# A change to a kernel

A Trainium2 kernel in raw Bass. Each change is traced through the code before it is run; then its result is given, and at the end why.

## The inputs

From the reference program:

~~~python
D_MODEL = 1024
BATCH = 1
SEQ = 256
DEPTH = 1
A_HEADS = 8
A_HEAD_DIM = 64
A_WIDTH = A_HEADS * A_HEAD_DIM
MOBA_BLOCK = 256
MOBA_TOPK = 3
MOBA_Q_CHUNK = 32
REL_BUCKETS = 32
REL_MAX_DIST = 128
B_HEADS = 8
B_HEAD_DIM = 64
B_WIDTH = B_HEADS * B_HEAD_DIM
DECAY_LORA = 64
AAA_LORA = 64
GATE_LORA = 160
GN_EPS = 64e-5
COL_A = 3 * A_WIDTH
COL_B = 3 * B_WIDTH + DECAY_LORA + AAA_LORA + GATE_LORA
COL_G = 2 * D_MODEL
TOTAL_IN = COL_A + COL_B + COL_G
PEER_HEADS = 8
PEER_NKEYS = 128
PEER_EXPERTS = PEER_NKEYS * PEER_NKEYS
PEER_TOPK = 16
PEER_QDIM = 256
PEER_HALF = PEER_QDIM // 2
PEER_CHUNK = 128
RMS_EPS = 1e-6
NEG = -1e30
kernel_name = 'moba_rwkv7_peer_hybrid'
_drawn_inputs = setup_inputs
def setup_inputs(seed: int = 0) -> dict:
    key = jax.random.key(seed)
    ks = jax.random.split(key, 26)
    f32 = jnp.float32
    L = DEPTH
    def nrm(k, shape, scale):
        return jax.random.normal(k, shape, f32) * scale
    ratio = jnp.arange(B_WIDTH, dtype=f32) / (B_WIDTH - 1)
    return {
        'x': nrm(ks[0], (BATCH, SEQ, D_MODEL), 1.0),
        'norm1_g': 1.0 + nrm(ks[1], (L, D_MODEL), 0.02),
        'w_in': nrm(ks[2], (L, D_MODEL, TOTAL_IN), D_MODEL ** -0.5),
        'rwkv_mu': jax.random.uniform(ks[3], (L, COL_B), f32),
        'w0': (-6.5 + 5.0 * ratio ** 0.85)[None, :] + nrm(ks[4], (L, B_WIDTH), 0.1),
        'w_lora_up': nrm(ks[5], (L, DECAY_LORA, B_WIDTH), 0.1),
        'a0': nrm(ks[6], (L, B_WIDTH), 0.1),
        'a_lora_up': nrm(ks[7], (L, AAA_LORA, B_WIDTH), AAA_LORA ** -0.5),
        'g_lora_up': nrm(ks[8], (L, GATE_LORA, B_WIDTH), GATE_LORA ** -0.5),
        'k_k': 0.85 + nrm(ks[9], (L, B_WIDTH), 0.05),
        'k_a': 1.0 + nrm(ks[10], (L, B_WIDTH), 0.05),
        'r_k': nrm(ks[11], (L, B_HEADS, B_HEAD_DIM), 0.1),
        'lnx_g': 1.0 + nrm(ks[12], (L, B_WIDTH), 0.02),
        'lnx_b': nrm(ks[13], (L, B_WIDTH), 0.02),
        'w_proj_a': nrm(ks[14], (L, A_WIDTH, D_MODEL), A_WIDTH ** -0.5),
        'w_proj_b': nrm(ks[15], (L, B_WIDTH, D_MODEL), B_WIDTH ** -0.5),
        'w_out': nrm(ks[16], (L, D_MODEL, D_MODEL), D_MODEL ** -0.5),
        'norm2_g': 1.0 + nrm(ks[17], (L, D_MODEL), 0.02),
        'peer_wq': nrm(ks[18], (L, D_MODEL, PEER_HEADS * PEER_QDIM), D_MODEL ** -0.5),
        'peer_subkeys': nrm(ks[19], (L, PEER_HEADS, 2, PEER_NKEYS, PEER_HALF), PEER_HALF ** -0.5),
        'peer_u': nrm(ks[20], (L, PEER_EXPERTS, D_MODEL), D_MODEL ** -0.5),
        'peer_v': nrm(ks[21], (L, PEER_EXPERTS, D_MODEL), 0.5),
        'rel_bias': nrm(ks[22], (A_HEADS, REL_BUCKETS), 0.5),
        'normf_g': 1.0 + nrm(ks[23], (D_MODEL,), 0.02),
    }
def setup_inputs(seed=0):
    import zlib
    import numpy as np
    out = dict(_drawn_inputs(seed))
    spreads = {}
    factors = {'lnx_g': 2.976, 'lnx_b': 2.873, 'normf_g': 2.902}
    for name, (base, spread) in spreads.items():
        noise = np.random.default_rng([zlib.crc32(name.encode()), seed]).standard_normal(out[name].shape)
        drawn = base * np.exp(spread * noise) if base else spread * noise
        out[name] = jnp.asarray(drawn.astype(out[name].dtype))
    for name, factor in factors.items():
        out[name] = (out[name] * factor).astype(out[name].dtype)
    return out
~~~

## The kernel

This version passes the check below. Parts that the changes do not touch are left out, as marked.

~~~python
import math
from contextlib import ExitStack
import concourse.bass as bass
from concourse import mybir
F32 = mybir.dt.float32
F32R = mybir.dt.float32r
F16 = mybir.dt.float16
U32 = mybir.dt.uint32
ALU = mybir.AluOpType
ACT = mybir.ActivationFunctionType
AX_X = mybir.AxisListType.X
P = 128
T = 256
# ... lines 14 to 18 left out
W = HEADS * HD
CT = W // P
# ... lines 21 to 25 left out
GATE_AT = [10, 12, 14] + list(range(30, 43))
U_QKV = 18
# ... lines 28 to 34 stand in the diff
LO_QUERY = 3
RMS_EPS = 1e-6
# ... lines 37 to 63 left out
def block_program(nc, x_t, w_in, w_proj, w_out, w_q, u_t, u_rows, v_t, vecs, gain_row, lora_wa, lora_g, rel_bias_t, bucket_onehot,
                  consts, subkeys_t, out):
    with ExitStack() as ctx:
        def sb(name, shape, dt=F32):
            return ctx.enter_context(nc.sbuf_tensor(name, shape, dt))
        def sem(name):
            return ctx.enter_context(nc.semaphore(name))
        arena_at = -(-nc.sbuf_base // 32) * 32
        arena = sb("arena", [P, P * T])
        xT = sb("xT", [P, KT, T])
        xb_at = -(-nc.sbuf_base // 32) * 32
        xb = sb("xb", [P, KT, 2, T], F32R)
        xh, xl = xb[:, :, 0, :], xb[:, :, 1, :]
# ... lines 77 to 114 left out
        PS = ctx.enter_context(nc.psum_tensor("PS", [P, 8, 512], F32))
# ... lines 116 to 119 left out
        blk = con[:, C_BLK:C_BLK + P]
# ... lines 121 to 138 left out
        def gate(m):
            if m < 4:
                return early_gates[:, m, :]
            if m < 7:
                return con[:, (C_M4 + T, C_M4 + 2 * T, C_NM1)[m - 4]:][:, 0:T]
            return area(3072 + T * (m - 7), T) if m < 10 else late_gates[:, m - 10, :]
        ob = nc.alloc_sbuf_tensor_at("ob", [P, 2, KT, T], F32R, offset=arena_at + 4 * 4096)
        oh, ol = ob[:, 0], ob[:, 1]
        R0 = 8192
# ... lines 148 to 160 left out
        mixw, mixg = area(R0 + 21504, 256, 1, T), area(R0 + 21760, 512, 2, T)
        kB, vB, rB = area(R0 + 16384, 1024, CT, T), area(R0 + 17408, 1024, CT, T), area(R0 + 18432, 1024, CT, T)
        mix = [mixw[:, 0, :]] + [kB[:, c, :] for c in range(CT)] + [mixg[:, c, :] for c in range(2)]
        mix += [rB[:, c, :] for c in range(CT)] + [vB[:, c, :] for c in range(CT)]
        rowsb = area(R0 + 1024, 512)
        relb = area(R0 + 1536, 8)
        lwa = area(R0 + 22528, 512)
        lg0 = area(R0 + 23040, 512)
        lg1 = area(R0 + 23552, 512)
        bonehot = area(R0 + 24064, 512)
        def slot(n):
            return area(R0 + 1024 * n, 1024, CT, T)
        gB, bonus, bh, kh, vtok = slot(0), slot(1), slot(4), slot(5), area(R0 + 6144, 1024, NT, W)
        KR = area(R0 + 2048, 2048, CT, 2, T)
        tokk = area(R0 + 7168, 512)
        tokb = area(R0 + 7680, 512)
        lw, aB = slot(8), slot(9)
        Lz = area(R0 + 10240, CT * 257, CT, 257)
        scan_ones, mids = PS[:, 3, T:2 * T], PS[:, 3, 0:20].rearrange("p (c n) -> p c n", n=5)
        fall_0 = area(R0 + 11524, 8, CT, NT)
        kk, k2 = area(R0 + 13324, 1024, CT, T), area(R0 + 14348, 1024, CT, T)
# ... lines 182 to 187 stand in the diff
        VT = [area(R0 + 19456, 512, 8, HD), area(R0 + 20480, 512, 8, HD)]
        P1, VA = area(R0 + 21504, 512, 8, HD), area(R0 + 22016, 512, 8, HD)
        Gs = area(R0 + 22528, 512)
        nSK = area(R0 + 23040, 1024, 2, 512)
# ... lines 192 to 197 stand in the diff
        row_tokens = area(P * TD + 3 * D + 2 * P, KT * TG, KT, TG)
        repeated = [xrep[:], area(P * TD + 4 * D, D)]
# ... lines 200 to 202 left out
        S = area(22528, 4096, 2, 16, P)
# ... lines 204 to 238 left out
        hi_made = sem("hi_made")
        lo_dve = sem("lo_made_by_vector")
        lo_pool = sem("lo_made_by_gpsimd")
# ... lines 242 to 252 stand in the diff
        xh_made, xl_dve, xl_pool = sem("xh_made"), sem("xl_made_by_vector"), sem("xl_made_by_gpsimd")
        inv_made, root_made = sem("inverse_made"), sem("root_made")
        kk_root, gn_root, kk_ps, kk_made = sem("kk_root"), sem("gn_root"), sem("kk_sums"), sem("kk_made")
        keep_made, mix_half, gates_bulk = sem("keep_made"), sem("mix_half"), sem("gates_bulk")
        eps_made, osq_made, on_made, oh_made = (sem("eps_made"), sem("o_squared"),
# ... lines 258 to 267 left out
        rkv_made, bon_ps, tok_ps, tok_sb = sem("rkv_made"), sem("bonus_ps"), sem("tok_ps"), sem("tok_sb")
# ... lines 269 to 273 left out
        kept = sem("unchanged_columns_kept")
        p1_act = sem("p1_copied_by_scalar")
# ... lines 276 to 281 stand in the diff
        qh_made, ql_made, h_kept, sums_made = (sem("query_high_made"), sem("query_low_made"), sem("h_kept"),
                                               sem("square_sums_made"))
# ... lines 284 to 291 left out
        halves_in, right_u, halves_u = (sem("halves_of_in_units_summed"),
# ... lines 293 to 308 left out
        def unit_bank(g):
            if g in MIX_AT:
                return MIX_AT.index(g) % 3
            return g % 2 if g >= U_QKV else 3
        def copied(g):
            return 2 + g + 1 - len([u for u in MIX_AT + list(range(26, 30)) if u <= g])
# ... lines 315 to 331 left out
        def _(sp):
            def load(src, j):
                sp.dma_start(raw[:, j, :], src).then_inc(landed[j], 16)
            for q in (0, 2, 3):
                sp.dma_start(xT[:, 2 * q:2 * q + 2, :], x_t[:, 2 * q:2 * q + 2, :]).then_inc(x_in[q], 16)
# ... lines 337 to 344 left out
            for g in range(RAW, U_PROJ):
                sp.wait_ge(unit_done, g - 3)
# ... lines 347 to 357 left out
            for g in range(U_PROJ, U_OUT):
                sp.wait_ge(unit_done, g - 3)
                load(w_proj[g - U_PROJ], g % 4)
            for g in range(U_OUT, U_Q):
                sp.wait_ge(unit_done, g - 3)
                load(w_out[g - U_OUT], g % 4)
            for g in range(U_Q, U_U):
                sp.wait_ge(unit_done, g - 3)
# ... lines 366 to 369 left out
            def load_expert(i, j):
                sp.wait_ge(unit_done, 4 * i + (U_U + j - 3))
# ... lines 372 to 401 left out
            for j in range(RAW):
                sp.wait_ge(unit_done, U_V + j - 3)
# ... lines 404 to 408 left out
            with sp.Fori(1, NKEYS // 8) as i:
                for j in range(2 * RAW):
                    sp.wait_ge(unit_done, 8 * i + (U_V + j - 7))
# ... lines 412 to 417 left out
        def _(pe):
# ... lines 419 to 423 left out
            def splits_ready(g, lo_sem, lo_count):
                pe.wait_ge(hi_made, g + 1)
                pe.wait_ge(lo_sem, lo_count)
            def product(ps, s, mh, ml, k0=0, k1=KT, tile_ready=None):
                for k in range(k0, k1):
                    if tile_ready:
                        tile_ready(k)
                    c = slice(P * k, P * k + P)
                    mm(ps, hi[:, s, c], mh[:, k, :], start=(k == k0), stop=False)
                    mm(ps, hi[:, s, c], ml[:, k, :], start=False, stop=False)
                    last = mm(ps, lo[:, s, c], mh[:, k, :], start=False, stop=(k == k1 - 1))
                return last
            def wide_product(bank, s, both, low_ready, tile_ready=None):
                for k in range(KT):
                    if tile_ready:
                        tile_ready(k)
                    mm(PS[:, bank, :], hi[:, s, P * k:P * k + P], both[:, k].rearrange("p s t -> p (s t)"), start=(k == 0),
                       stop=False, skip_group_check=True)
                pe.wait_ge(lo_pool, low_ready)
                for k in range(KT):
                    last = mm(PS[:, bank, 0:T], lo[:, s, P * k:P * k + P], both[:, k, 0, :], start=False, stop=(k == KT - 1),
                              skip_group_check=True)
                return last
# ... lines 447 to 461 left out
            pe.sem_inc(act_evac, 2)
            pe.sem_inc(hot_ps, 2)
            pe.wait_ge(ones_made, 2)
            for _ in range(16):
                mm(PS[:, 3, 0:224], warm[:, 0:P], warm[:, 0:224], start=True, stop=True)
            for q in range(4):
                pe.wait_ge(sq_dve, q + 1)
                for k in (2 * q, 2 * q + 1):
                    last = mm(PS[:, 7, 0:T], ones, sq[:, k, :], start=(k == 0), stop=(k == KT - 1))
            last.then_inc(ss_ps, 1)
            def low_last(g):
                pe.wait_ge(hi_made, g + 1)
# ... lines 474 to 482 left out
                else:
                    pe.wait_ge(lo_pool, g + 1 - LO_FIRST)
                for k in range(KT):
                    last = mm(PS[:, g, 0:T], lo[:, g, P * k:P * k + P], uh[:, k, :], start=False, stop=(k == KT - 1))
                last.then_inc(unit_done, 1)
# ... lines 488 to 490 left out
            def low_weights_last(g, mh, ml, tile_ready=None):
# ... lines 492 to 498 left out
                pe.wait_ge(lo_pool, g + 1 - LO_FIRST)
# ... lines 500 to 502 left out
            def in_unit(g, tile_ready=None):
                pe.wait_ge(hi_made, g + 1)
                before = [p for p in range(g) if unit_bank(p) == unit_bank(g) and p not in range(26, 30)]
                if before and before[-1] in WIDE:
                    pe.wait_ge(halves_in, WIDE.index(before[-1]) + 1)
                elif before and before[-1] in MIX_AT:
                    pe.wait_ge(mix_made, MIX_AT.index(before[-1]) + 1)
                elif before:
                    pe.wait_ge(act_evac, copied(before[-1]))
                if g == GATE_AT[0]:
                    pe.wait_ge(mid_made, 1)
                if g in WIDE:
                    wide_product(unit_bank(g), g % 4, xb, g + 1 - LO_FIRST).then_inc(unit_done, 1)
                elif g < PLAIN_UNITS:
                    low_weights_last(g, uh, ul).then_inc(unit_done, 1)
                else:
                    low_weights_last(g, xh, xl, tile_ready).then_inc(unit_done, 1)
# ... lines 520 to 529 left out
            for c in range(CT):
                col, o = slice(P * c, P * c + P), slice(T * (c % 2), T * (c % 2) + T)
                b = 3 + 2 * (c // 2)
                mm(PS[:, b, o], lwa[0:LORA, col], mixw[0:LORA, 0, :], start=True, stop=True)
                last = mm(PS[:, b + 1, o], lwa[LORA:P, col], mixw[LORA:P, 0, :], start=True, stop=True)
                if c % 2:
# ... lines 536 to 541 stand in the diff
                              stop=True)
                    if c % 2:
                        last.then_inc(done, 1)
# ... lines 545 to 548 left out
            head_sums(KK_BANKS, tmp, kk_ps)
# ... lines 550 to 556 left out
                if c % 2:
                    last.then_inc(g_lor_ps, 1)
# ... lines 559 to 567 stand in the diff
                for c in range(CT):
                    o, tokens = PS[:, bank, P * c:P * c + P], src[:, c, P * n:P * n + P]
# ... lines 570 to 572 left out
            for k in range(0, 16, 2):
# ... lines 574 to 583 left out
                if k % 4 == 2:
                    units(U_QKV + CT + k // 4)
            pe.wait_ge(tok_sb, 4)
            def value_unit(g):
                splits_ready(g, lo_pool, g + 1 - LO_FIRST)
                for k in (2 * (g - 26), 2 * (g - 26) + 1):
                    c = slice(W * (k % 2), W * (k % 2) + W)
                    for n in range(NT):
                        o, t = PS[:, 2 + n, :], slice(P * n, P * n + P)
                        mm(o, xh[:, k, t], hi[:, g % 4, c], start=(k == 0), stop=False)
                        mm(o, xl[:, k, t], hi[:, g % 4, c], start=False, stop=False)
                        last = mm(o, xh[:, k, t], lo[:, g % 4, c], start=False, stop=(k == KT - 1))
                last.then_inc(unit_done, 1)
# ... lines 597 to 603 stand in the diff
                if h == 3:
                    pe.wait_ge(xt_dve, 1)
# ... lines 606 to 612 left out
            def level_blocks(s):
                for m in (2 * (s % 4), 2 * (s % 4) + 1):
                    for d in range(2):
                        yield m, half_rows(d), 1 - d if s >= STEPS - 4 else d
# ... lines 617 to 679 left out
            for n in range(NT):
# ... lines 681 to 690 left out
                for c in range(CT):
                    for h in range(2):
                        right = slice(W // 2 * h + HD * c, W // 2 * h + HD * c + HD)
                        mm(PS[half_rows(h), 4, right], WT[half_rows(h), 4 * n + c, :], Gs[half_rows(h), right], start=True, stop=True)
                for c in range(CT):
                    for h in range(2):
                        right = slice(W // 2 * h + HD * c, W // 2 * h + HD * c + HD)
# ... lines 698 to 735 left out
            for h in range(HEADS):
                b, c = HD * (h % 2), h // 2
                o = PS[b:b + HD, 2 + c // 2, T * (c % 2):T * (c % 2) + T]
                mm(o, vtokA[:, 0, HD * h:HD * h + HD], PT01[:, h, :], start=True, stop=False)
# ... lines 740 to 747 stand in the diff
            pe.wait_ge(ob_made, 2)
            for g in range(U_PROJ, U_OUT):
                k = g - U_PROJ
                splits_ready(g, lo_pool, g + 1 - LO_FIRST)
                if k == 2:
                    pe.wait_ge(act_evac, 2 + evacs)
                if k >= 4:
                    pe.wait_ge(y_made, k - 3)
                product(PS[:, PROJ_BANKS[k % 4], 0:T], g % 4, oh, ol, 0, 4)
# ... lines 757 to 769 stand in the diff
                late = 1 if first and j == 0 else 0
                for k in range(KT - late):
                    if tile_ready:
                        tile_ready(k)
                    mm(both_out, hi[:, w, P * k:P * k + P], ob[:, :, k, :], start=(k == 0), stop=False, skip_group_check=True)
                if first and j == 0:
                    pe.wait_ge(lo_dve, LO_FIRST + 1)
                elif first:
                    pe.wait_ge(lo_pool, U_Q - LO_FIRST + j)
                else:
                    pe.wait_ge(lo_dve, 4 * i + (U_Q + j + 1 + LO_DVE_Q))
                for k in range(KT):
                    if late and k == KT - 1:
                        tile_ready(k)
# ... lines 784 to 786 left out
                last.then_inc(unit_done, 1)
            pe.wait_ge(act_evac, ACT_IN + 2)
# ... lines 789 to 819 left out
            def expert_unit(i, j, tile_ready=None):
                pe.wait_ge(hi_made, 4 * i + (U_U + j + 1))
# ... lines 822 to 827 left out
                pe.wait_ge(lo_pool, 4 * i + (LO_POOL_IN + j + 1))
# ... lines 829 to 831 left out
                last.then_inc(unit_done, 1)
# ... lines 833 to 857 left out
            with pe.Fori(1, PICKS_AT + 1) as i:
                for j in range(4):
                    pe.wait_ge(act_evac, 4 * i + (evacs + 2 + j - 3))
# ... lines 861 to 866 left out
            with pe.Fori(PICKS_AT + 1, FIRST // 4) as i:
                for j in range(4):
                    pe.wait_ge(act_evac, 4 * i + (evacs + 2 + j - 3))
                    expert_unit(i, j)
            pe.wait_ge(picks_sb, 3)
            for j in range(4):
                pe.wait_ge(act_evac, evacs + 2 + FIRST + j - 3)
# ... lines 874 to 893 left out
            def value_ready(i, j):
                pe.wait_ge(hi_made, 8 * i + (U_V + j + 1))
# ... lines 896 to 957 left out
        def _(act):
            def make_hi(G, j):
                act.wait_ge(landed[j], 16 * G + 16)
                nc.scalar.copy(hi[:, j, :], raw[:, j, :]).then_inc(hi_made, 1)
# ... lines 962 to 966 left out
            def operand_high(n, k0=0, k1=KT):
                for k in range(k0, k1):
                    act.wait_ge(scaled, KT * n + (k if n else k | 1) + 1)
                    tokens = slice(0, TD) if n else slice(0, T)
                    nc.scalar.copy(joined[:, k, tokens], normed(n, k)[:, tokens]).then_inc(xh_made, 1)
            nc.scalar.dma_start(vec[:, 0:NVEC], vecs).then_inc(vec_in, 16)
            nc.scalar.dma_start(xT[:, 2:4, :], x_t[:, 2:4, :]).then_inc(x_in[1], 16)
            nc.scalar.preload_act_table(ACT.Sqrt)
            act.wait_ge(vec_in, 16)
# ... lines 976 to 981 left out
            act.wait_ge(ss_ps, 1)
# ... lines 983 to 987 left out
            nc.scalar.copy(PS[:, 7, 0:T], x_rms).then_inc(x_inv_made, 1)
            def finished(g):
# ... lines 990 to 994 left out
                else:
                    act.wait_ge(unit_done, g + 1)
# ... lines 997 to 1001 left out
            def evac(*gs):
                for g in gs:
                    c = (g - U_QKV) % CT
                    if g < U_QKV + CT:
                        nc.scalar.copy(query_reversed(qA[:, c, :]), finished(g).rearrange("p (n t) -> p n t", t=P)
                                       ).then_inc(act_evac, 1)
                    else:
                        nc.scalar.copy(kA[:, c, :], finished(g)).then_inc(act_evac, 1)
            def gate_evac(*gs):
                for g in gs:
                    nc.scalar.activation(gate(GATE_AT.index(g)), finished(g), ACT.Sigmoid).then_inc(act_evac, 1)
            def gate_copy(*gs):
                for g in gs:
                    nc.scalar.copy(gate(GATE_AT.index(g)), finished(g)).then_inc(act_evac, 1)
# ... lines 1016 to 1026 left out
            nc.scalar.copy(rowsb[0:HEADS, :], PS[0:HEADS, 3, :]).then_inc(rows_sb, 1)
# ... lines 1028 to 1050 left out
            for b in range(2):
                act.wait_ge(g_lor_ps, b + 1)
                nc.scalar.copy(gB[:, 2 * b:2 * b + 2, :].rearrange("p a b -> p (a b)"), PS[:, 4 + b, :]).then_inc(lor_g, 1)
# ... lines 1054 to 1080 left out
            gate_copy(14)
            falling(2, 3)
# ... lines 1083 to 1088 stand in the diff
                nc.scalar.copy(dst, PS[:, (6, 7, 2, 3)[n], :]).then_inc(tok_sb, 1)
            evac(*range(22, 26))
            act.wait_ge(mat_sb, 16)
            nc.scalar.copy(PS[:, 5, 0:4 * HD], con[:, C_NM1:C_NM1 + 4 * HD]).then_inc(masks_ps, 1)
            for g in range(26, 31):
                hi_ahead(g, 0, 0)
            act.wait_ge(unit_done, 30)
            for n in range(NT):
                nc.scalar.copy(vtokA[:, n, :], PS[:, 2 + n, :]).then_inc(vA_sb, 1)
# ... lines 1098 to 1102 left out
            def first_copied(s):
                act.wait_ge(p1_ps, s + 1)
                nc.scalar.copy(P1[:, pairs(s % 4), :], level_bank(s % 4)).then_inc(p1_act, 1)
            for h in range(4):
                exponential(h, 0)
            for s in range(STEPS):
                act.wait_ge(flip_ps, s + 1)
                nc.scalar.copy(W8[:, pairs(s % 4), :], level_bank(s % 4)).then_inc(flip_sb, 1)
                if s > STEPS - 8:
                    first_copied(s - 1)
                elif 1 <= s < 5:
# ... lines 1114 to 1125 left out
            def p_columns(*heads):
                for h in heads:
                    act.wait_ge(pt_ps, h + 1)
                    nc.scalar.copy(PT01[:, h, :], PS[:, 6 + h % 2, 0:T]).then_inc(pt_sb, 1)
                    nc.scalar.copy(PT2[:, h, :], PS[:, 6 + h % 2, T:T + P]).then_inc(pt_sb, 1)
# ... lines 1131 to 1143 left out
            act.wait_ge(act_evac, copied(30))
            nc.scalar.activation(early_gates[:], early_gates[:], ACT.Sigmoid).then_inc(gates_bulk, 1)
            act.wait_ge(o_ps, 1)
# ... lines 1147 to 1152 stand in the diff
            for b in range(2):
                act.wait_ge(var_ps, b + 1)
# ... lines 1155 to 1157 left out
            def output_high(b):
                act.wait_ge(on_made, b + 1)
                nc.scalar.copy(oh[:, 4 + 2 * b:6 + 2 * b, :].rearrange("p a b -> p (a b)"), PS[:, 6 + b, :]
                               ).then_inc(oh_made, 1)
            gate_copy(37, 38, 39)
            output_high(0)
# ... lines 1164 to 1170 stand in the diff
                if k + 1 < KT:
                    hi_ahead(g + 1, 0, 0)
                act.wait_ge(ysum_made, k + 1)
                nc.scalar.copy(xh[:, k, :], PS[:, PROJ_BANKS[k % 4], 0:T]).then_inc(yh_made, 1)
            for g in range(U_OUT, U_Q):
                k = g - U_OUT
                hi_ahead(g, 0, 0)
                h = PS[:, OUT_BANKS[k % 4], 0:T]
                act.wait_ge(h_made, k + 1)
                nc.scalar.activation(oh[:, k, :], h, ACT.Copy, scale=vec[:, V_N2 + k:V_N2 + k + 1]).then_inc(qh_made, 1)
                nc.scalar.copy(xT[:, k, :], h).then_inc(h_kept, 1)
            def query_evac(i, j, cast=True):
                if cast:
                    hi_ahead(U_Q, i, j)
                act.wait_ge(unit_done, 4 * i + (U_Q + j + 1))
                nc.scalar.copy(qT[:, 4 * i + j, :], PS[:, j, T:2 * T]).then_inc(act_evac, 1)
# ... lines 1187 to 1196 left out
            nc.scalar.copy(row_tokens, xn[:, :, TD:T]).then_inc(row_tokens_made, 1)
# ... lines 1198 to 1207 left out
            def right_copy(i, j):
                act.wait_ge(unit_done, 4 * i + (U_U + j + 1))
                nc.scalar.copy(coef[:, 4 * i + j, :], PS[:, U_BANKS[j], TD:2 * TD]).then_inc(right_u, 1)
            def first_half_gelu(i, j):
                act.wait_ge(halves_u, 4 * i + (j + 1))
                nc.scalar.activation(area(0, P * TD)[:, bass.ds(4 * TD * i + TD * j, TD)], PS[:, U_BANKS[j % 4], 0:TD],
                                     ACT.Gelu).then_inc(act_evac, 1)
# ... lines 1215 to 1256 left out
            def value_hi(i, j):
                arrival, before = value_landing(j % 8)
                act.wait_ge(arrival, 16 * (i + j // 8) + 16 * before + 16)
                nc.scalar.copy(hi[:, (U_V + j) % 4, :], value_raw(j % 8)).then_inc(hi_made, 1)
            def second_right_copy(i, j, last=False):
# ... lines 1262 to 1265 left out
                act.wait_ge(unit_done, 4 * i + (U_U + FIRST + j + 1))
                nc.scalar.copy(right2[:, j % 2, :], PS[:, U_BANKS[j], TD:2 * TD]).then_inc(right_u, 1)
            def second_half_gelu(i, j):
                act.wait_ge(halves_u, 4 * i + (FIRST + j + 1))
                h = PS[:, U_BANKS[j % 4], 0:TD]
                nc.scalar.activation(h, h, ACT.Gelu).then_inc(act_evac, 1)
# ... lines 1272 to 1284 left out
            for n in range(4 * final - 8, 4 * final):
# ... lines 1286 to 1289 left out
                if n == SECOND:
                    act.wait_ge(gates_used, SECOND + 2)
                    for u in range(2):
                        nc.scalar.copy(coef_slot(u)[:, 0:TD], coef[:, u, :]).then_inc(gh_made, 1)
            early_dots, late_dots = COLUMNS[1], COLUMNS[0]
            def make_gh(i, j):
                act.wait_ge(unit_done, 4 * i + (U_V + j - 3))
                nc.scalar.copy(coef_slot(4 + j)[:, 0:TD], coef[:, 4 * i + j, :]).then_inc(gh_made, 1)
# ... lines 1298 to 1350 left out
        def _(pool):
            def make_lo(base, i, j):
                pool.wait_ge(hi_made, 4 * i + (base + j + 1))
                w = (base + j) % 4
                nc.gpsimd.tensor_tensor(lo[:, w, :], raw[:, w, :], hi[:, w, :].bitcast(F32),
                                        ALU.subtract).then_inc(lo_pool, 1)
            def operand_low():
                for k in range(XL_POOL):
                    pool.wait_ge(xh_made, KT + k + 1)
                    nc.gpsimd.tensor_tensor(joined[:, k, TD:2 * TD], xn[:, k, 0:TD], joined[:, k, 0:TD].bitcast(F32),
                                            ALU.subtract).then_inc(xl_pool, 1)
# ... lines 1362 to 1411 left out
        def _(dve):
            steps = [0]
            def link(ins):
                steps[0] += 1
                ins.then_inc(dve_step, 1)
                dve.wait_ge(dve_step, steps[0])
            V = nc.vector
            def make_lo(base, i, j):
                w = (base + j) % 4
                dve.wait_ge(hi_made, 4 * i + (base + j + 1))
                V.tensor_tensor(lo[:, w, :], raw[:, w, :], hi[:, w, :].bitcast(F32),
                                ALU.subtract).then_inc(lo_dve, 1)
            def per_channel(a):
                return vec[:, a:a + 1]
            def rms_inverse(dst, src, inv):
                link(V.tensor_scalar(dst, src, 1.0 / D, RMS_EPS, ALU.mult, ALU.add))
                V.reciprocal(dst, dst).then_inc(inv, 1)
            def rms_scale(n, gain, bank, k0=0, k1=KT):
                if n:
                    dve.wait_ge(rms_ps, 1)
                for k in range(k0, k1):
                    V.scalar_tensor_tensor(out=normed(n, k), in0=xT[:, k, :], scalar=per_channel(gain + k),
                                           in1=PS[:, bank, 0:T], op0=ALU.mult, op1=ALU.mult).then_inc(scaled, 1)
            def operand_low(n, k0, k1):
                for k in range(k0, k1):
                    dve.wait_ge(xh_made, KT * n + (k if n else k | 1) + 1)
                    cols = TD if n else T
                    V.tensor_tensor(joined[:, k, cols:2 * cols], normed(n, k)[:, 0:cols], joined[:, k, 0:cols].bitcast(F32),
                                    ALU.subtract).then_inc(xl_dve, 1)
            V.memset(warm[:].bitcast(F32), 1.0).then_inc(ones_made, 1)
            V.memset(ones, 1.0).then_inc(ones_made, 1)
            V.memset(lg1, 0.0).then_inc(dve_step, 1)
            V.memset(relb[0:64, :], NEG).then_inc(dve_step, 1)
            steps[0] += 2
            V.memset(gn_eps, GN_EPS).then_inc(eps_made, 1)
# ... lines 1447 to 1453 stand in the diff
                        v, right = kA[:, g - U_QKV - CT, :], PS[:, unit_bank(g), T:2 * T]
                    dve.wait_ge(act_evac, copied(g))
                    V.tensor_tensor(v, right, v, ALU.add).then_inc(halves_in, 1)
            def expert_halves(i, j):
                dve.wait_ge(right_u, 4 * i + (j + 1))
                left = PS[:, U_BANKS[j], 0:TD]
                V.tensor_tensor(left, left, coef[:, 4 * i + j, :], ALU.add).then_inc(halves_u, 1)
# ... lines 1461 to 1467 left out
            def square_x(q):
                dve.wait_ge(x_in[q], 16)
                x2 = xT[:, 2 * q:2 * q + 2, :]
                V.tensor_tensor(sq[:, 2 * q:2 * q + 2, :], x2, x2, ALU.mult).then_inc(sq_dve, 1)
            def split_low(*ks):
                for k in ks:
                    dve.wait_ge(uh_made, k + 1)
                    V.scalar_tensor_tensor(out=ul[:, k, :], in0=xT[:, k, :], scalar=per_channel(V_N1 + k),
                                           in1=uh[:, k, :].bitcast(F32), op0=ALU.mult, op1=ALU.subtract).then_inc(ul_made, 1)
# ... lines 1477 to 1485 left out
            dve.wait_ge(vec_in, 16)
            V.tensor_scalar(vec[:, V_KEEP:V_KEEP + NMIX], vec[:, V_MU:V_MU + NMIX], -1.0, 1.0, ALU.mult,
                            ALU.add).then_inc(keep_made, 1)
            def rescale(g):
                dve.wait_ge(unit_done, g + 1)
                V.tensor_tensor(PS[:, unit_bank(g), 0:T], PS[:, unit_bank(g), 0:T], x_rms, ALU.mult).then_inc(unit_scaled, 1)
            def mix_in(*gs):
                for g in gs:
# ... lines 1494 to 1496 left out
                    V.scalar_tensor_tensor(out=mix[g][:, 1:T], in0=PS[:, unit_bank(MIX_AT[g]), 0:T - 1], scalar=per_channel(V_MU + g),
                                           in1=mix[g][:, 1:T], op0=ALU.mult, op1=ALU.add).then_inc(mix_made, 1)
# ... lines 1499 to 1555 left out
            link(V.scalar_tensor_tensor(out=k2, in0=k2, scalar=1.0, in1=kB, op0=ALU.add, op1=ALU.mult))
# ... lines 1557 to 1559 left out
            for c in range(CT):
                last = V.scalar_tensor_tensor(out=rk[:, c, :], in0=rB[:, c, :], scalar=per_channel(V_RK + c),
                                              in1=k2[:, c, :], op0=ALU.mult, op1=ALU.mult)
            last.then_inc(rkv_made, 1)
# ... lines 1564 to 1571 left out
            V.tensor_tensor(turn(KR[:, :, 0, :])[..., 1:P], fall[..., 0:P - 1], turn(kk)[..., 1:P], ALU.mult)
            V.tensor_tensor(KR[:, :, 0, 0:T:P], kk[:, :, 0:T:P], fall_0, ALU.mult)
# ... lines 1574 to 1579 stand in the diff
            dve.wait_ge(mix_made, NMIX)
            for b in range(2):
# ... lines 1582 to 1585 left out
            dve.wait_ge(rkv_made, 2)
# ... lines 1587 to 1589 left out
            for k in range(16):
# ... lines 1591 to 1594 left out
                if k % 4 == 3:
                    unit_halves(U_QKV + CT + k // 4)
# ... lines 1597 to 1601 left out
            for d in range(2):
                last = V.tensor_tensor(S8[half_rows(d)].rearrange("p (n c) t -> p n c t", n=2),
                                       triangle(0)[half_rows(d), :, :, half_rows(d)],
                                       triangle(1)[half_rows(d), :, :, half_rows(d)], ALU.add)
# ... lines 1606 to 1612 left out
            for h in range(HEADS):
                dve.wait_ge(sc_ps, h + 1)
                V.scalar_tensor_tensor(out=Sb[:, h, :], in0=PS[:, S_BANKS[h % 4], 0:384], scalar=HD ** -0.5,
                                       in1=Sb[:, h, :], op0=ALU.mult, op1=ALU.add).then_inc(sc_sb, 1)
# ... lines 1617 to 1650 left out
            for n in range(NT):
                dve.wait_ge(g_ps, n + 1)
                V.tensor_copy(Gs.rearrange("p (a b) -> p a b", a=2), PS[:, 2:4, 0:T]).then_inc(g_sb, 1)
                if n:
                    for c in range(CT):
                        V.scalar_tensor_tensor(out=bonus[:, c, :], in0=bonus[:, c, :], scalar=per_channel(V_LB + c),
                                               in1=gB[:, c, :], op0=ALU.add, op1=ALU.mult)
# ... lines 1658 to 1673 left out
            for b in range(2):
                dve.wait_ge(osq_made, b + 1)
# ... lines 1676 to 1681 stand in the diff
                link(V.tensor_copy(heads[0], o))
                V.tensor_tensor(heads[1], o, heads[0].bitcast(F32), ALU.subtract).then_inc(oa_made, 1)
# ... lines 1684 to 1690 stand in the diff
            for b in range(2):
                V.tensor_tensor(half_bank(b), half_bank(b), bonus[:, 2 * b:2 * b + 2, :], ALU.add).then_inc(on_made, 1)
            for b in range(2):
# ... lines 1694 to 1699 stand in the diff
                                ALU.subtract).then_inc(y_made, 1)
            dve.wait_ge(act_evac, 2 + ACT_IN)
            dve.wait_ge(gates_bulk, 2)
            for k in range(KT):
                pa, pb = PS[:, PROJ_BANKS[k % 4], 0:T], PS[:, PROJ_BANKS[k % 4], T:2 * T]
                dve.wait_ge(unit_done, U_PROJ + k + 1)
                yb = xn[:, k % 2, :]
                V.tensor_tensor(pa, pa, gate(k), ALU.mult)
                link(V.tensor_tensor(yb, pb, gate(KT + k), ALU.mult))
                V.tensor_tensor(pa, pa, yb, ALU.add).then_inc(ysum_made, 1)
# ... lines 1710 to 1712 left out
            def query_low(k):
                dve.wait_ge(qh_made, k + 1)
                dve.wait_ge(h_kept, k + 1)
                V.scalar_tensor_tensor(out=ol[:, k, :], in0=PS[:, OUT_BANKS[k % 4], 0:T], scalar=per_channel(V_N2 + k),
                                       in1=oh[:, k, :].bitcast(F32), op0=ALU.mult, op1=ALU.subtract).then_inc(ql_made, 1)
            def square(k):
                h = PS[:, OUT_BANKS[k % 4], 0:T]
                dve.wait_ge(h_kept, k + 1)
                V.tensor_tensor(sq[:, k, :], h, xT[:, k, :], ALU.mult).then_inc(sq_made, 1)
# ... lines 1722 to 1727 stand in the diff
                    query_low(k - 1)
                if k == 6:
# ... lines 1730 to 1732 left out
            def query_halves(i, j):
                dve.wait_ge(act_evac, 4 * i + (2 + ACT_IN + j + 1))
                q = qT[:, 4 * i + j, :]
                V.tensor_tensor(q, PS[:, j % 4, 0:T], q, ALU.add).then_inc(halves_q, 1)
            dve.wait_ge(sq_made, KT)
            V.tensor_reduce(gt[:], sq.rearrange("p k t -> p t k"), AX_X, ALU.add).then_inc(sums_made, 1)
# ... lines 1739 to 1761 left out
            for n in range(NT):
# ... lines 1763 to 1835 left out
                V.tensor_tensor(b3, b3, best_ps.unsqueeze(2).to_broadcast([P, HEADS, TOPK]),
                                ALU.subtract).then_inc(shift_made, 1)
# ... lines 1838 to 1845 left out
            V.scalar_tensor_tensor(out=staged[tail_tokens, 0, :].bitcast(U32), in0=i2s[tail_tokens, 1, :], scalar=float(NKEYS),
                                   in1=i1s[tail_tokens, 1, :], op0=ALU.mult, op1=ALU.add).then_inc(staged_made, 1)
            dve.wait_ge(picks_made, 1)
            V.tensor_copy(staged[tail_tokens, 1, :], bvs[tail_tokens, 1, :]).then_inc(staged_made, 1)
            for taker, n in zip(takers, GROUPS):
                V.tensor_reduce(taker, ident.rearrange("p (q t) -> p t q", t=n), AX_X, ALU.add).then_inc(taker_made, 1)
# ... lines 1852 to 2021 left out
OUT_BANKS = [2, 3, 4, 5]
# ... lines 2023 to 2027 left out
def shape_constants(np):
# ... lines 2029 to 2040 left out
    low, even = lower_left(1), (r // 2 % 2 == 0)[None, :]
# ... lines 2042 to 2119 left out
~~~

## The check

Each version is built for the chip and then run in the instruction-level simulator with its race detector on. The run must end, and the outputs must be finite and agree with the reference within bounds. A version can fail by a data race, a semaphore race, a deadlock, NaN or inf, wrong values, a read of memory that it has not written, or a refusal by the build. The simulator fills memory that was never written with NaN and refuses most reads of bytes that still belong to an earlier tile. The race detector takes semaphore waits and drains, with what follows from them, as order. Queue order serves between TensorE's matmuls and transposes, except in the row-tile case below; on another engine it does not order a compute instruction's write after an earlier compute instruction's read, whatever the distance. It also counts as data races, when nothing orders them, two engines on one PSUM bank and 32-partition quadrant, reads included; two matmuls from different row tiles of one tiling mode into one bank and quadrant; and two Pool instructions in which different Q7 cores both read or both write the same 16 partitions, the cores being counted from each operand's start partition. A wait on an engine's compute instruction covers its earlier compute instructions. Most reads of SBUF or PSUM bytes last written under another tensor's name are refused, padding included.

## Change 1, to the kernel above

~~~diff
--- before.py
+++ after.py
@@ -28,7 +28,7 @@
 ACT_IN = 2 * CT + NB_GATE
 U_PROJ = NMIX + ACT_IN + CT
 LO_FIRST = 1
-WIDE = list(range(18, 26))
+WIDE = list(range(18, 26)) + list(range(37, 43))
 PLAIN_UNITS = 6
 NKEYS = 128
 TOPK = 16
@@ -182,6 +182,9 @@
         grow = PS[:, 4:6, :].rearrange("p b (c t) -> p (b c) t", c=2)
         fall = PS[:, 6:8, :].rearrange("p b (c n t) -> p (b c) n t", c=2, n=2)
         tmp, rk = area(R0 + 19456, 1024, CT, T), area(R0 + 20480, 1024, CT, T)
+        blk_bonus = nc.alloc_sbuf_tensor_at("blk_bonus", [P, P], F32R, offset=arena_at + 4 * (R0 + 22528))
+        rk_high = nc.alloc_sbuf_tensor_at("rk_high", [P, CT, T], F32R, offset=arena_at + 4 * (R0 + 8192))
+        rk_low = nc.alloc_sbuf_tensor_at("rk_low", [P, CT, T], F32R, offset=arena_at + 4 * (R0 + 20480))
         mats = area(R0 + 8192, 8192, 16, 4, P)
         S32 = area(R0 + 16896, 512, 8, HD)
         S8, W8, WT = area(R0 + 16384, 512, 8, HD), area(R0 + 17408, 512, 8, HD), area(R0 + 18432, 512, 8, HD)
@@ -192,6 +195,9 @@
         ST = area(R0 + 24064, 512, 2, CT, HD)
         turned = area(R0 + 4096, 512, CT, P)
         rstd, osq = area(R0 + 17408, 1024, CT, T), area(R0 + 18432, 1024, CT, T)
+        blk_var = nc.alloc_sbuf_tensor_at("blk_var", [P, P], F32R, offset=arena_at + 4 * (R0 + 21504))
+        osq_high = nc.alloc_sbuf_tensor_at("osq_high", [P, CT, T], F32R, offset=arena_at + 4 * (R0 + 19456))
+        osq_low = nc.alloc_sbuf_tensor_at("osq_low", [P, CT, T], F32R, offset=arena_at + 4 * (R0 + 20480))
         coef = area(0, P * TD, P, TD)
         rows_at = [area(P * TD + D * n, D) for n in ROW_BLOCKS]
         staged = area(P * TD + 3 * D, 2 * P, 2, P)
@@ -242,11 +248,10 @@
         unit_done = sem("unit_multiplied")
         act_evac = sem("act_evacuated")
         dve_step = sem("dve_step")
-        act_step = sem("act_step")
         const_in, mask_in = sem("const_in"), sem("mask_in")
         x_in = [sem(f"x_in{q}") for q in range(4)]
-        vec_in, ones_made, sq_act, sq_dve, ss_ps = (sem("vec_in"), sem("ones_made"), sem("x_squared_by_scalar"),
-                                                    sem("x_squared_by_vector"), sem("x_square_sums"))
+        vec_in, ones_made, sq_dve, ss_ps = (sem("vec_in"), sem("ones_made"), sem("x_squared_by_vector"),
+                                            sem("x_square_sums"))
         uh_made, ul_made, x_root, unit_scaled = sem("uh_made"), sem("ul_made"), sem("x_root"), sem("unit_scaled")
         x_inv_made, x_rms_made = sem("x_inverse_made"), sem("x_rms_kept")
         sq_made, ss_made, rms_ps, scaled = sem("sq_made"), sem("ss_made"), sem("rms_spread"), sem("scaled")
@@ -276,6 +281,7 @@
         p1_ps, p1_sb, x_ps, x_sb = sem("p1_ps"), sem("p1_sb"), sem("x_ps"), sem("x_sb")
         g_ps, g_sb, sk_ps, sk_sb, st_ps, st_sb = (sem("g_ps"), sem("g_sb"), sem("sk_ps"), sem("sk_sb"), sem("st_ps"),
                                                   sem("st_sb"))
+        head_high, head_low = sem("head_terms_high_made"), sem("head_terms_low_made")
         o_ps, var_ps, ob_made = sem("o_ps"), sem("var_ps"), sem("ob_made")
         y_made, h_made = sem("y_made"), sem("h_made")
         ysum_made, yh_made = sem("gated_sum_made"), sem("y_high_made")
@@ -536,6 +542,12 @@
                     last.then_inc(lor_ps, 1)
             units(5)
             in_unit(6, low_part_made(0))
+            def head_sums_of_parts(banks, ones_at, high, low):
+                for c in range(CT):
+                    o = PS[:, banks[c // 2], T * (c % 2):T * (c % 2) + T]
+                    mm(o, ones_at[:], high[:, c, :], start=True, stop=False)
+                    last = mm(o, ones_at[:], low[:, c, :], start=False, stop=True)
+                    yield c, last
             def head_sums(banks, src, done):
                 for c in range(CT):
                     last = mm(PS[:, banks[c // 2], T * (c % 2):T * (c % 2) + T], blk, src[:, c, :], start=True,
@@ -559,9 +571,10 @@
             units(*range(9, U_QKV + CT))
             pe.wait_ge(rkv_made, 2)
             pe.wait_ge(lor_g, 2)
-            for c in range(CT):
-                last = mm(PS[:, 4 + c // 2, T * (c % 2):T * (c % 2) + T], blk, rk[:, c, :], start=True, stop=True)
-            last.then_inc(bon_ps, 1)
+            pe.wait_ge(head_low, 1)
+            for c, last in head_sums_of_parts((4, 5), blk_bonus, rk_high, rk_low):
+                if c == CT - 1:
+                    last.then_inc(bon_ps, 1)
             pe.wait_ge(mix_made, NMIX)
             pe.wait_ge(act_evac, copied(GATE_AT[2]))
             for bank, src, n in ((6, vB, 0), (7, vB, 1), (2, kh, 0), (3, bh, 0)):
@@ -597,7 +610,7 @@
             for g in range(26, 29):
                 value_unit(g)
             pe.wait_ge(mat_sb, 16)
-            pe.wait_ge(halves_in, len(WIDE))
+            pe.wait_ge(halves_in, 2 * CT)
             for h in range(HEADS):
                 b, c = HD * (h % 2), h // 2
                 bank = S_BANKS[h % 4]
@@ -740,8 +753,10 @@
                 last = mm(o[:, P:T], vtokA[:, 1, HD * h:HD * h + HD], PT2[:, h, :], start=False, stop=True)
                 if h % 4 == 3:
                     last.then_inc(oa_ps, 1)
-            pe.wait_ge(osq_made, 2)
-            head_sums((4, 5), osq, var_ps)
+            pe.wait_ge(head_low, 3)
+            for c, last in head_sums_of_parts((4, 5), blk_var, osq_high, osq_low):
+                if c % 2:
+                    last.then_inc(var_ps, 1)
             units(*range(37, U_PROJ))
             evacs = ACT_IN
             pe.wait_ge(oa_made, 2)
@@ -757,13 +772,13 @@
                 product(PS[:, PROJ_BANKS[k % 4], T:2 * T], g % 4, oh, ol, 4, 8).then_inc(unit_done, 1)
             for g in range(U_OUT, U_Q):
                 k = g - U_OUT
-                splits_ready(g, lo_pool, g + 1 - LO_FIRST)
+                pe.wait_ge(hi_made, g + 1)
                 if k >= 4:
                     pe.wait_ge(ql_made, k - 3)
                     pe.wait_ge(sq_made, k - 3)
                     pe.wait_ge(h_kept, k - 3)
-                product(PS[:, OUT_BANKS[k % 4], 0:T], g % 4, xh, xl,
-                        tile_ready=(lambda k: pe.wait_ge(y_made, k + 1)) if k == 0 else None).then_inc(unit_done, 1)
+                wide_product(OUT_BANKS[k % 4], g % 4, xb, g + 1 - LO_FIRST,
+                             tile_ready=(lambda k: pe.wait_ge(y_made, k + 1)) if k == 0 else None).then_inc(unit_done, 1)
             def query_unit(i, j, tile_ready=None, first=False):
                 pe.wait_ge(hi_made, 4 * i + (U_Q + j + 1))
                 w, both_out = (U_Q + j) % 4, PS[:, j, :].rearrange("p (s t) -> p s t", s=2)
@@ -1083,6 +1098,9 @@
             mix_evac(12, 13)
             nc.scalar.activation(small[:, 48:52], small[:, 52:56], ACT.Exp, scale=decay).then_inc(e_made, 1)
             mix_evac(14)
+            act.wait_ge(rkv_made, 1)
+            nc.scalar.copy(blk_bonus[:], blk)
+            nc.scalar.copy(rk_high[:], rk).then_inc(head_high, 1)
             evac(18, 19, 20, 21)
             for n, dst in enumerate((vtok[:, 0, :], vtok[:, 1, :], tokk, tokb)):
                 act.wait_ge(tok_ps, n + 1)
@@ -1147,6 +1165,10 @@
             for b in range(2):
                 nc.scalar.activation(osq[:, 2 * b:2 * b + 2, :].rearrange("p a b -> p (a b)"), PS[:, 6 + b, :],
                                      ACT.Square).then_inc(osq_made, 1)
+            nc.scalar.copy(blk_var[:], blk)
+            for b in range(2):
+                act.wait_ge(osq_made, b + 1)
+                nc.scalar.copy(osq_high[:, 2 * b:2 * b + 2, :], osq[:, 2 * b:2 * b + 2, :]).then_inc(head_high, 1)
             gate_evac(36)
             nc.scalar.preload_act_table(ACT.Sqrt)
             act.wait_ge(eps_made, 1)
@@ -1164,7 +1186,7 @@
             output_high(1)
             gate_copy(40, 41, 42)
             hi_ahead(U_PROJ, 0, 0)
-            act.wait_ge(act_evac, copied(42))
+            act.wait_ge(halves_in, len(WIDE))
             nc.scalar.activation(late_gates, late_gates, ACT.Sigmoid).then_inc(gates_bulk, 1)
             for g in range(U_PROJ, U_OUT):
                 k = g - U_PROJ
@@ -1447,7 +1469,9 @@
             V.memset(rms_eps, RMS_EPS).then_inc(eps_made, 1)
             def unit_halves(*gs):
                 for g in gs:
-                    if g < U_QKV + CT:
+                    if g in GATE_AT:
+                        v, right = gate(GATE_AT.index(g)), PS[:, unit_bank(g), T:2 * T]
+                    elif g < U_QKV + CT:
                         v, right = query_reversed(qA[:, g - U_QKV, :]), PS[:, unit_bank(g), T:2 * T]
                         right = right.rearrange("p (n t) -> p n t", t=P)
                     else:
@@ -1574,6 +1598,8 @@
             mix_in(13)
             V.tensor_tensor(turn(KR[:, :, 1, :]), fall, turn(rB), ALU.mult).then_inc(rkv_made, 1)
             mix_in(14)
+            dve.wait_ge(head_high, 1)
+            V.tensor_tensor(rk_low[:], rk, rk_high[:].bitcast(F32), ALU.subtract).then_inc(head_low, 1)
             unit_halves(18, 19, 20, 21)
             dve.wait_ge(rows_out, 16)
             dve.wait_ge(bon_ps, 1)
@@ -1676,6 +1702,10 @@
                 last = V.tensor_tensor(half_bank(b), half_bank(b), gB[:, 2 * b:2 * b + 2, :], ALU.mult)
             link(last)
             for b in range(2):
+                dve.wait_ge(head_high, b + 2)
+                V.tensor_tensor(osq_low[:, 2 * b:2 * b + 2, :], osq[:, 2 * b:2 * b + 2, :],
+                                osq_high[:, 2 * b:2 * b + 2, :].bitcast(F32), ALU.subtract).then_inc(head_low, 1)
+            for b in range(2):
                 dve.wait_ge(oa_ps, b + 1)
                 o = query_reversed(PS[:, 2 + b, :])
                 heads = [t[:, 2 * b:2 * b + 2, :].rearrange("p a (n t) -> p (a n) t", t=P) for t in (oh, ol)]
@@ -1684,7 +1714,10 @@
             for b in range(2):
                 dve.wait_ge(gn_root, b + 1)
                 last = V.reciprocal(rstd[:, 2 * b:2 * b + 2, :], rstd[:, 2 * b:2 * b + 2, :])
+                if b == 0:
+                    unit_halves(37)
             link(last)
+            unit_halves(38)
             for b in range(2):
                 last = V.tensor_tensor(half_bank(b), half_bank(b), rstd[:, 2 * b:2 * b + 2, :], ALU.mult)
             link(last)
@@ -1694,6 +1727,7 @@
                 dve.wait_ge(oh_made, b + 1)
                 V.tensor_tensor(ol[:, 4 + 2 * b:6 + 2 * b, :], half_bank(b), oh[:, 4 + 2 * b:6 + 2 * b, :].bitcast(F32),
                                 ALU.subtract).then_inc(ob_made, 1)
+            unit_halves(39, 40, 41, 42)
             def y_low(k):
                 dve.wait_ge(yh_made, k + 1)
                 V.tensor_tensor(xl[:, k, :], PS[:, PROJ_BANKS[k % 4], 0:T], xh[:, k, :].bitcast(F32),
@@ -1722,6 +1756,7 @@
             for k in range(KT):
                 h = PS[:, OUT_BANKS[k % 4], 0:T]
                 dve.wait_ge(unit_done, U_OUT + k + 1)
+                link(V.tensor_tensor(xT[:, k, :], PS[:, OUT_BANKS[k % 4], T:2 * T], xT[:, k, :], ALU.add))
                 V.tensor_tensor(h, xT[:, k, :], h, ALU.add).then_inc(h_made, 1)
                 if k:
                     square(k - 1)
~~~

### Trace

1. Hunks in order.
- WIDE gains 37..42 (14 entries).
- New aliases for the bonus sums: blk_bonus (R0+22528), rk_high (R0+8192), rk_low (R0+20480).
- New aliases for the variance sums: blk_var (R0+21504), osq_high (R0+19456), osq_low (R0+20480).
- act_step and sq_act are dropped; head_high and head_low are added.
- PE: head_sums_of_parts is added and used for the bonus (banks 4,5) and the variance (banks 4,5). The attention wait becomes `2 * CT`. The out units use wide_product.
- ACT: casts of blk, rk and osq; the late-gate wait moves to halves_in.
- DVE: unit_halves handles gates; rk_low and osq_low are made; halves 37..42 are placed; the out loop adds the right half into xT.

2. Counts. CT=4, NMIX=15 and ACT_IN=24 give U_PROJ=43, so units 37..42 are the last gates, `late_gates` indices 0..5. halves_in: 18..21 and 22..25 give 8, then 37..42 give 9..14. The attention wait of 8 equals the old len(WIDE). `WIDE.index(37)+1` is 9, and unit 39 (bank 1, previous user 37) waits for 9. Unit 42 waits for index(40)+1 = 12. The DVE order 37, 38, 39..42 matches.

3. Does the late-gate chain deadlock? PE gives var_ps twice before unit 37. ACT then makes gn_root 1 and 2, and copies 37 and 38. DVE takes gn_root 1, adds half 37, takes gn_root 2, adds half 38. PE runs 39 after halves_in 9 and 40 after 10. ACT copies 39 and waits for on_made, which DVE gives after half 38 with no later gate needed. DVE then waits for oh_made 1 and 2, which ACT gives before gate_copy(40). DVE adds half 39, PE runs 41, half 40 releases 42. No cycle shows. Weight loads need only unit_done g-3, so slots also advance.

4. Are the late gate values right? wide_product puts (hi+lo)·xh in 0:T and hi·xl in T:2T. ACT copies the left, as for 18..25; DVE waits for `copied(g)` and adds the right. ACT then waits for halves_in 14 before the bulk Sigmoid, which orders its own read of the copies as well as DVE's writes. The old wait on copied(42) is implied, because half 42 waits for that value.

5. Does the projection overwrite banks 0/1 while DVE still reads right halves 41 and 42? ob_made 2 comes before `unit_halves(39, 40, 41, 42)`, and at k=2 PE waits only for act_evac 26, the same value half 42 waits for. That alone would leave PE against DVE. But PE at k=2 also needs hi_made 46. ACT issues `hi_ahead(U_PROJ, 0, 0)` before `act.wait_ge(halves_in, len(WIDE))`, and the casts of 44 and 45 in its loop after it. Thus hi_made 45 and 46 follow all 14 halves, ordering k=1 onward. For k=0, PROJ_BANKS[0] is not printed. The old code had no wait there against ACT's copies of 41 and 42 out of banks 0/1, so that bank cannot be one of them in a version free of bank races. The chain closes it.

6. Bonus parts. DVE finishes rk and gives rkv_made 1; ACT waits for it, copies blk and rk, and gives head_high 1. DVE waits, then writes rk_low over rk with identical shape and offset, elementwise in place. head_low 1 goes to PE, which covers blk_bonus through ACT's earlier instruction. rk_high lies on lw (slot 8), whose decay is in Lz before fall and KR are formed. The printed code after rkv_made 1 reads fall, kk and rB, not lw. blk_bonus lies on lwa, read by the LoRA matmuls whose results feed rk. mats overwrites rk_high only after DVE's `dve.wait_ge(bon_ps, 1)`, and Gs comes much later behind g_ps.

7. Could ACT's new rkv_made wait stall DVE or PE? ACT has already done mix_evac(12,13,14) and the Exp. PE unit 20 needs halves_in 1, from DVE half 18, from ACT evac(18), which needs head_high only behind rkv_made 1. rkv_made 1 rests on kk sums that PE issued before units 9..21. mix_in(14) has its evacuation already. This is a line, not a loop.

8. Does ACT read blk before its load is ordered? The kk head sums on PE read blk, DVE consumes them, and rkv_made 1 follows. The order passes to ACT.

9. Variance parts. osq occupies R0+18432..19456, osq_high 19456..20480, osq_low 20480..21504 and blk_var 21504..21632: no overlap. They lie on VT, the gaps and P1, all scan buffers; osq itself already covers WT behind the same o_ps wait. ACT waits for osq_made 1 and 2 before reading osq. head_high goes to 2 and 3, matching `b + 2`; head_low goes to 2 and 3, matching PE's wait for 3. That wait replaces osq_made 2 and implies it. Whether an unseen prefetch or late_gates uses this range cannot be read from the printed lines.

10. PSUM flags in the sums: each half-bank group is start then stop before the next start. The Trainium skill's PSUM page says `first_mm` clears bits, not data, over the bank, so the finished left group survives. var_ps still rises at c=1 and c=3, and ACT touches bank 4 only after PE moved to bank 5. blk is copied as F32R; rk and osq are split high and low, so precision holds as elsewhere.

11. Out units. hi_made g+1 and lo_pool g+1-LO_FIRST are still waited for. For k=0 the y_made waits precede each tile; xb carries both xh and xl. DVE does xT += right, linked, then h = xT + left, each with one PSUM input. ACT overwrites xT only after h_made. At k=4, bank 2 is rewritten after h_kept 1, which follows DVE's read of the right half. The link raises dve_step and the Python count together.

12. DVE `last` around half 37: link takes the b=1 reciprocal, issued after unit_halves(37), so both reciprocals are covered. The new operands are SBUF or single PSUM inputs on ACT and DVE, legal there.

13. Weighing: no printed line fails. The riskiest new access is DVE's read of bank 0/1 right halves against projection k=2, ordered through ACT's halves_in wait and the later hi_made. What remains is unseen occupancy of the arena at the new aliases. The forecast is that the version passes.

Verdict before the run: it passes the check (chance of passing: 81 in 100).

### Result

The version failed with a data race.

~~~text
PsumBankConflict: PSUM bank conflict (core 0): PE WRITE(PS) and the earlier DVE READ(PS) both use PSUM bank 0, partitions 0-31, and nothing orders them: the earlier instruction is DVE instruction #245 and engine PE is only synchronized with DVE instructions through #243.
Prior Instruction I-7244 : DVE TensorTensor wait:S[act_evacuated]>=26 out=[dt.float32@arena_set+1280:[[32768, 128], [1, 256]]] in=[dt.float32@PS_set+256:[[4096, 128], [1, 256]], dt.float32@arena_set+1280:[[32768, 128], [1, 256]]] op=AluOpType.add  update:S[halves_of_in_units_summed]++1
Current Instruction I-2363 :  PE Matmult wait:S[act_evacuated]>=26 out=[dt.float32@PS_set:[[4096, 128], [1, 256]]] in=[dt.float32r@ob_61_set:[[4096, 128], [1, 256]], dt.float32r@hi_set+1024:[[4096, 128], [1, 128]]] start_tensor_calc=True stop_tensor_calc=False tile_size=(128, 128) tile_position=(0, 0) 
~~~

## Trying a fix

DVE #245 is `unit_halves` for unit 42: it waits for `copied(42)`, 2 + 43 - 19 = 26, reads `PS` bank 0 from column 256 and raises `halves_in`. The PE matmul is the first write of projection `k == 2`, whose only bank guard is act_evac 26. That counts ACT's left copy. PE last heard of DVE at #243, half 40, awaited before unit 42. Adding 37..42 to `WIDE` created the unguarded right-half reads. Step 5 saw this gap but closed it through hi_made 46; the message disproves that, likely because the left-out `hi_ahead` casts further ahead. PE must have `halves_in` at `len(WIDE)`, 14, before `k == 2`. A wait there also covers half 41 in bank 1; the old guard implies that `k` 0 and 1 use neither bank.

~~~diff
--- before.py
+++ after.py
@@ -767,4 +767,5 @@
                 if k == 2:
                     pe.wait_ge(act_evac, 2 + evacs)
+                    pe.wait_ge(halves_in, len(WIDE))
                 if k >= 4:
                     pe.wait_ge(y_made, k - 3)
~~~

Count 14 arrives with half 42, and a wait on it covers half 41, so both right-half reads precede the writes of banks 0 and 1. DVE reaches half 42 after `ob_made` 2 and the copies of 41 and 42, none of which needs projection `k == 2`, so no deadlock follows. The remaining risk is a second fault in the out units, which the run has not yet reached; their printed bank guards cover the new right-half reads. Chance of passing: 86 in 100.

The patched version passed the check.

The run confirms that the half wait closes the race and that no second fault shows; the patched version was not run on a chip. It cures the fault and keeps all of the change. The kept `pe.wait_ge(act_evac, 2 + evacs)` is now redundant, since half 42 waits for that value itself; the new wait could stand in its place. The reading of `hi_ahead` guesses at left-out lines, and the run tested neither that reading nor the removal of the old wait.

## Why change 1 failed

The rule, from the check, is that two engines on one PSUM bank and quadrant need an order, reads included. By the Trainium skill's PSUM page, a TensorE write overlapping a VectorE read there raises `PSUM_COLLISION` on trn2 and can give the read wrong data, so the fault is real on a chip. Before the change ACT's copy was the last read of these banks, and the act_evac wait counted it.

The trace in hindsight. Step 5 reached the right pair and the right observation, "the same value half 42 waits for", then closed it wrongly with "Thus hi_made 45 and 46 follow all 14 halves". That took `hi_ahead(g + 1, 0, 0)` to cast exactly unit g+1 at that point, though the printed lines do not show its body and the name suggests a cast further ahead. A cast issued before ACT's halves wait is the likely reason that the chain failed.

Step 13 inherited the error by taking the pair as ordered. Step 4 stands, since it orders ACT, not PE. The patched version passed with the wait put on PE itself.

To carry over. When a change adds a reader on another engine after an existing PSUM evacuation, find every wait that frees that bank and check that it, or another chain of waits, orders the new last reader before the next write. Do not take a chain through a helper whose body is not printed as proof of that order.
